# A change to a kernel

A Trainium2 kernel in raw Bass. Each change is traced through the code before it is run; then its result is given, and at the end why.

## The inputs

From the reference program:

~~~python
D_MODEL = 1024
BATCH = 1
SEQ = 512
DEPTH = 1
DEC_BATCH = 8
DEC_SEQ = 4
PAST_LEN = 4096
PAGE_SIZE = 128
MLA_HEADS = 8
QK_NOPE = 64
QK_ROPE = 32
V_HEAD = 64
Q_LORA = 256
KV_LORA = 128
FOX_HEADS = 8
FOX_HEAD_DIM = 64
FOX_W = FOX_HEADS * FOX_HEAD_DIM
MIX_WIDTH = MLA_HEADS * V_HEAD + FOX_W
IN_SIZES = (Q_LORA, KV_LORA, QK_ROPE, FOX_W, FOX_W, FOX_W, FOX_HEADS)
N_IN = sum(IN_SIZES)
IN_SPLITS = tuple(int(v) for v in np.cumsum(IN_SIZES)[:-1])
N_GROUPS = 4
EXPERTS_PER_GROUP = 8
TOP_K = 2
D_EXPERT = 256
Q_BLOCK = 128
ROPE_THETA = 10000.0
EPS = 1e-6
NEG = -1e30
MLA_SCALE = (QK_NOPE + QK_ROPE) ** -0.5
FOX_SCALE = FOX_HEAD_DIM ** -0.5
kernel_name = "hymba_mla_fox_hier_moe_step"
~~~

The reference program's inputs, by name, type and shape:

~~~text
x_prompt: float32 [1, 512, 1024]
x_sample: float32 [8, 4, 1024]
cache_mla_latent: float32 [320, 1, 128, 128]
cache_mla_krope: float32 [320, 1, 128, 32]
cache_fox_k: float32 [320, 1, 128, 8, 64]
cache_fox_v: float32 [320, 1, 128, 8, 64]
cache_fox_logf: float32 [320, 1, 128, 8]
page_table: int32 [8, 32]
c_prompt: float32 [1, 1024]
c_sample: float32 [8, 1024]
w_ada: float32 [1, 1024, 6144]
b_ada: float32 [1, 6144]
g_pre_mix: float32 [1, 1024]
g_post_mix: float32 [1, 1024]
g_pre_ffn: float32 [1, 1024]
g_post_ffn: float32 [1, 1024]
w_in: float32 [1, 1024, 1960]
b_forget: float32 [1, 8]
g_q_lora: float32 [1, 256]
g_kv_lora: float32 [1, 128]
w_uq: float32 [1, 256, 8, 96]
w_uk: float32 [1, 8, 128, 64]
w_uv: float32 [1, 8, 128, 64]
w_o: float32 [1, 1024, 1024]
w_group_router: float32 [1, 1024, 4]
b_group_router: float32 [1, 4]
w_expert_router: float32 [1, 1024, 4, 8]
b_expert_router: float32 [1, 4, 8]
w_gate: float32 [1, 4, 8, 1024, 256]
w_up: float32 [1, 4, 8, 1024, 256]
w_down: float32 [1, 4, 8, 256, 1024]
~~~

## The kernel

This version passes the check below. Parts that the changes do not touch are left out, as marked.

~~~python
from contextlib import ExitStack
import numpy as np
import concourse.bass as bass
from concourse import mybir
F32 = mybir.dt.float32
I32 = mybir.dt.int32
U32 = mybir.dt.uint32
ALU = mybir.AluOpType
ACT = mybir.ActivationFunctionType
AX = mybir.AxisListType
P = 128
D = 1024
KD = D // P
SEQ, NB, NS = 512, 8, 4
RS = NB * NS
PT = SEQ // P
NT = PT + 1
TOK = SEQ + RS
H = 8
QL, KL, R, NOPE, VH, FD = 256, 128, 32, 64, 64, 64
# ... lines 21 to 32 left out
KB = 1 - (CAP - TOK) // OB
OVER = 2 * TOK // (CAP + 1)
SLOTS = EXP * CAP + OVER * OB
EMPTY = 8192.0
EPS = 1e-6
NEG = -1e30
MLA_SCALE = (NOPE + R) ** -0.5
# ... lines 40 to 45 stand in the diff
        where[name] = (at, a.shape[1])
        at += a.shape[1]
        parts.append(a.astype(np.float32))
    return np.concatenate(parts, axis=1), where
def constants():
    p = np.arange(P)
# ... lines 52 to 55 left out
    tab["negtri"] = -1.0 * np.concatenate([p[:, None] <= p[None, :], np.ones((P, SEQ - P))], axis=1)
# ... lines 57 to 59 left out
    g, hh = p // HQ, (p % HQ) // NS
    tab["spread"] = np.concatenate(
        [(j[:, None] == CJ * c + g[None, :]) & (h[:, None] == hh[None, :]) for c in range(4)], axis=1)
    tab["mod32"] = (p[:, None] % HQ) == (p[None, :] % HQ)
    half = R // 2
    inv = np.power(np.float32(10000.0), (-np.arange(half, dtype=np.float32) / np.float32(half)))
    pos = np.zeros((P, NT), np.float32)
    pos[:, :PT] = (np.arange(SEQ).reshape(PT, P)).T
# ... lines 68 to 75 left out
    m = np.zeros((P, HQ))
# ... lines 77 to 79 left out
    m[:HQ] = np.tile(np.where(np.arange(NS)[None, :] <= (np.arange(HQ) % NS)[:, None], 0.0, NEG), (1, 2))
# ... lines 81 to 103 left out
    def bank(self, name):
        return self.at[name] % 2
# ... lines 106 to 113 left out
def layer(nc, a, o, cst, where, h2_rows, slot_rows, y_rows, cst2, where2):
    U = Units(LOOP_UNITS)
    with ExitStack() as ctx:
        ps = ctx.enter_context(nc.psum_tensor("ps", [P, 4096], F32))
        used = [0]
        def region(n):
            used[0] += n
            return ctx.enter_context(nc.sbuf_tensor(f"region{used[0]}", [P, n], F32))
# ... lines 122 to 126 left out
        def split(v, **k):
            (key, n), = k.items()
            return v.rearrange(f"p (a {key}) -> p a {key}", **k)
        s = {}
        def sem(name):
            if name not in s:
                s[name] = ctx.enter_context(nc.semaphore(name))
            return s[name]
        def bank(i, n=512):
            return ps[:, 512 * i:512 * i + n]
# ... lines 137 to 142 left out
        hT = split(sb(KD * TOK, HT0), b=TOK)
        G = sb(2 * D)
        modT = split(sb(4 * KD * 9), b=9)
# ... lines 146 to 166 left out
        bfg, brt = vec[:, QL + KL:QL + KL + H], vec[:, QL + KL + H:]
        st = sb(40)
        idx = sb(NB * (NC + 1) + 16)
        SCR = (region(52900 - used[0]), 0)
# ... lines 171 to 173 left out
        xn = [sb(D, plus(R2, 6144)), sb(D, plus(R2, 7168))]
# ... lines 175 to 216 left out
        qa_b, qr_b = lp(HQ), lp(HQ)
# ... lines 218 to 221 left out
        pnT = lp(2 * HQ)
        m2, mn, bia = lp(2), lp(2), lp(2)
        mx4 = vec[:, 0:2 * 160]
        sm, smn, rin = lp(2), lp(2), lp(2)
        Osb = lfT
        nm, psm, prc = lp(8), lp(8), lp(8)
        consts1 = lp(4)
        wo = split(sb(KD * D, SCR), b=D)
        gb = sb(D, plus(SCR, 8192))
# ... lines 231 to 236 stand in the diff
        rtmp = [sb(NT * 8, plus(rt0, 340 + 40 * i)) for i in range(8)]
        EW = plus(SCR, 15400)
        wgu = [split(sb(KD * 2 * F, at), b=2 * F) for at in (ZF0, QA0, SCR, plus(SCR, 6144))]
        wdn = [split(sb(2 * D, at), b=D) for at in (plus(ZF0, 4096), EW, plus(SCR, 4096), plus(SCR, 10240))]
        hg = [sb(D, plus(EW, 2048)), sb(D, plus(EW, 3072))]
        gu_s, act_s = sb(GW, plus(EW, 4096)), split(sb(2 * CAP, plus(EW, 4480)), b=CAP)
        actT = split(sb(2 * CAP, plus(EW, 4672)), b=CAP)
        hgT = split(sb(KD * CAP, HT0), b=CAP)
        ysb = [sb(D, plus(HT0, D)), sb(D, plus(HT0, 2 * D))]
        pair = [[sb(D, plus(SCR, D * (2 * t + j)) if t < PT else plus(ZF0, D * j)) for j in range(2)] for t in range(NT)]
        ysum = [sb(D, plus(ZF0, 4 * D)), sb(D, plus(ZF0, 5 * D))]
        qflat = qr.rearrange("p t n -> p (t n)")
        pick = [split(qflat[:, 160 * j:160 * j + 160], b=EXP) for j in range(2)]
        both, place, yplace, scr32 = [split(qflat[:, 160 * j:160 * j + 160], b=EXP) for j in range(2, 6)]
# ... lines 251 to 264 left out
        KIND_F, KIND_M = 0, 1
        block = ctx.enter_context(nc.Block())
        rows = [P] * PT + [RS]
# ... lines 268 to 272 left out
        def _(sp):
            sp.dma_start(ctab, cst).then_inc(sem("const_in"), 16)
            sp.dma_start(c9[0:1, :], a["c_prompt"]).then_inc(sem("c_in"), 16)
            sp.dma_start(c9[1:1 + NB, :], a["c_sample"]).then_inc(sem("c_in"), 16)
            w_ada = a["w_ada"][0].rearrange("(k p) n -> p k n", p=P)
            for n in range(12):
# ... lines 279 to 281 left out
                if n == 0:
                    sp.dma_start(b9[0:9, :], a["b_ada"].broadcast_to([9, 6 * D])).then_inc(sem("g_in"), 16)
                    for i, nme in enumerate(names):
                        sp.dma_start(g9[0:9, i, :], a[nme].broadcast_to([9, D])).then_inc(sem("g_in"), 16)
                    for ap, nme in ((gq, "g_q_lora"), (gkv, "g_kv_lora"), (bfg, "b_forget"), (brt[:, 0:NG], "b_group_router")):
                        sp.dma_start(ap, a[nme].broadcast_to([P, ap.shape[1]])).then_inc(sem("vec_in"), 16)
                    sp.dma_start(brt[:, NG:36], a["b_expert_router"].rearrange("l g e -> l (g e)").broadcast_to([P, 32])).then_inc(sem("vec_in"), 16)
                    sp.dma_start(x[:, 0:PT, :], a["x_prompt"][0].rearrange("(t p) n -> p t n", p=P)).then_inc(sem("rows_in"), 16)
                    sp.wait_ge(sem("x_zeroed"), 1)
# ... lines 291 to 302 left out
            sp.wait_ge(sem("modT"), 1)
# ... lines 304 to 317 left out
            for b in range(NB):
# ... lines 319 to 323 left out
            for i in range(4):
                sp.wait_ge(sem("fox_pv"), NC * (NB - 1) + 5 + i)
                sp.dma_start(wo[:, 2 * i:2 * i + 2, :], w_o[:, 2 * i:2 * i + 2, :]).then_inc(sem("wo_in"), 16)
# ... lines 327 to 330 left out
            sp.wait_ge(sem("mixT_a"), PT)
            sp.wait_ge(sem("mixT_d"), PT)
            sp.dma_start(x[:, 0:PT, :], a["x_prompt"][0].rearrange("(t p) n -> p t n", p=P)).then_inc(sem("rows_in"), 16)
            sp.wait_ge(sem("x_zeroed"), 2)
            sp.dma_start(x[0:RS, PT, :], a["x_sample"].rearrange("b s n -> (b s) n")).then_inc(sem("rows_in"), 16)
            sp.dma_start(wr[:, :, 0:NG], a["w_group_router"][0].rearrange("(k p) g -> p k g", p=P)).then_inc(sem("wr_in"), 16)
            sp.dma_start(wr[:, :, NG:36], a["w_expert_router"][0].rearrange("(k p) g e -> p k (g e)", p=P)).then_inc(sem("wr_in"), 16)
            wg = a["w_gate"].rearrange("l g e (k p) f -> (l g e) p k f", p=P)
            wu = a["w_up"].rearrange("l g e (k p) f -> (l g e) p k f", p=P)
            wd = a["w_down"].rearrange("l g e (k p) n -> (l g e) p k n", p=P)
            def load_expert(e, q, done):
                for src, dst in ((wg, wgu[q][:, :, 0:F]), (wu, wgu[q][:, :, F:2 * F]), (wd, wdn[q][:, :, :])):
                    sp.dma_start(dst, src[bass.ds(e, 1)].rearrange("e p k f -> (e p) k f")).then_inc(done, 16)
            for q in range(2):
# ... lines 345 to 355 stand in the diff
                    load_expert(4 * i + q, q, sem(f"ew_in{q}"))
            sp.wait_ge(sem("olist"), 1)
            flag = sp.value_load(olisti[0:1, OVER:OVER + 1], min_val=0, max_val=OVER)
            with sp.If(flag > 0):
                sp.wait_ge(sem("down"), EXP)
                for m in range(OVER):
# ... lines 362 to 364 left out
                    load_expert(e, 0, sem("ew_in0"))
                    for half in range(2):
                        n = 2 * m + half
                        if n:
                            sp.wait_ge(sem("y_over"), 16 * n)
                        at = EXP * CAP + OB * m + half * (OB - CAP)
# ... lines 371 to 373 left out
            for t in range(NT):
                if t >= 3:
                    sp.wait_ge(sem(f"pair_in{t % 3}"), 32)
                for j in range(2):
                    sp.dma_start(pair[t][j][0:rows[t], :], y_rows[j * TOK + t * P:j * TOK + t * P + rows[t], :]).then_inc(sem(f"pair_in{t % 3}"), 16)
            for t in range(NT):
                sp.wait_ge(sem("y_done"), t + 1)
                dst = o["y_prompt"][0, t * P:(t + 1) * P, :] if t < PT else o["y_sample"].rearrange("b s n -> (b s) n")
                sp.dma_start(dst, x[0:rows[t], t, :]).then_inc(sem("y_out"), 16)
            sp.wait_ge(sem("y_out"), 16 * NT)
        @block.gpsimd
        def _(pool):
            pool.memset(x[:, PT, :], 0.0).then_inc(sem("x_zeroed"), 1)
# ... lines 387 to 395 left out
            pool.tensor_scalar(basef, basef, float(QPP), C["quarter"], ALU.mult, ALU.add).then_inc(sem("idx"), 1)
# ... lines 397 to 400 left out
            for c in range(NC):
                pool.tensor_scalar(c_idx[:, c * NB:(c + 1) * NB], basef, float(NC), float(c), ALU.mult, ALU.add).then_inc(sem("idx"), 1)
# ... lines 403 to 405 left out
            pool.wait_ge(sem("modT"), 1)
# ... lines 407 to 418 left out
            for b in range(NB):
# ... lines 420 to 423 left out
                for n in range(2 * NC):
# ... lines 425 to 438 left out
                    gather(flat(slot[n % 4]), fk_rows if n < NC else fv_rows,
                           c_idx[:, c * NB + b:c * NB + b + 1], sem(f"slot{n % 4}"))
            pool.wait_ge(sem("mixT_d"), PT)
            pool.wait_ge(sem("mixT_a"), PT)
            pool.memset(x[:, PT, :], 0.0).then_inc(sem("x_zeroed"), 1)
            pool.wait_ge(sem("loop_done"), 3)
            for q in range(2):
                pool.memset(hg[q], 0.0).then_inc(sem("x_zeroed"), 1)
# ... lines 447 to 460 left out
            pool.tensor_scalar(tokf, tabf, float(TOK), -float(TOK), ALU.is_ge, ALU.mult).then_inc(sem("placei"), 1)
            pool.wait_ge(sem("placei"), 2)
            pool.tensor_tensor(tokf, tokf, tabf, ALU.add).then_inc(sem("placei"), 1)
# ... lines 464 to 467 left out
            pool.wait_ge(sem("x_zeroed"), 4)
            pool.wait_ge(sem("h2_out0"), 48)
            pool.wait_ge(sem("h2_out1"), 32)
# ... lines 471 to 491 left out
            with pool.If(flag > 0):
                for n in range(2 * OVER):
                    pool.wait_ge(sem("ocol_in"), 16 * (n + 1))
                    pool.tensor_scalar(otokf, ocolf, float(TOK), -float(TOK), ALU.is_ge, ALU.mult).then_inc(sem("placei"), 1)
                    pool.wait_ge(sem("placei"), 5 + 4 * n + 1)
                    pool.tensor_tensor(otokf, otokf, ocolf, ALU.add).then_inc(sem("placei"), 1)
# ... lines 498 to 508 left out
        def _(act):
            act.wait_ge(sem("c_in"), 32)
            act.activation(cs9[0:9, :], c9[0:9, :], ACT.Silu).then_inc(sem("cs"), 1)
            def norm_stats(v):
                for t in range(NT):
                    if t:
                        act.wait_ge(sem("sq"), NT * v + t)
                    act.activation(ps[:, 0:D], x[:, t, :], ACT.Square, accum_out=st[:, t:t + 1]).then_inc(sem("sq"), 1)
                act.wait_ge(sem("ms"), v + 1)
                act.activation(st[:, 0:NT], st[:, 0:NT], ACT.Sqrt).then_inc(sem("rt"), 1)
            def modulate(v):
                for t in range(PT):
                    act.wait_ge(sem("xn_used"), NT * v + t + 1)
# ... lines 522 to 527 stand in the diff
            norm_stats(0)
            act.wait_ge(sem("modT"), 1)
            modulate(0)
            for n in range(0, 20, 2):
                act.wait_ge(sem("z_ps"), n + 1)
                if n == 0:
                    act.wait_ge(sem("z_zero"), 2)
                i, t = n // NT, n % NT
                d = zdst(i, t)
                act.activation(d, bank(n % 4)[0:rows[t], 0:d.shape[1]], ACT.Copy).then_inc(sem("z_a"), 1)
            act.wait_ge(sem("z_d"), 10)
            act.wait_ge(sem("z_a"), 10)
            for t in range(NT):
                if t:
                    act.wait_ge(sem("lsq"), 2 * t)
                act.activation(bank(6, 256), zc[:, t, 0:QL], ACT.Square, accum_out=st[:, 10 + t:11 + t]).then_inc(sem("lsq"), 1)
                act.activation(bank(7, 128), zc[:, t, QL:QL + KL], ACT.Square, accum_out=st[:, 15 + t:16 + t]).then_inc(sem("lsq"), 1)
            act.wait_ge(sem("lms"), 2)
            act.activation(st[:, 10:20], st[:, 10:20], ACT.Sqrt).then_inc(sem("lrt"), 1)
            act.wait_ge(sem("forget_d"), 1)
            act.activation(tmp[1].rearrange("p a b -> p (a b)")[:, 0:NT * H], tmp[1].rearrange("p a b -> p (a b)")[:, 0:NT * H], ACT.Exp, scale=-1.0).then_inc(sem("forget_a"), 1)
# ... lines 549 to 552 left out
            for b in range(NB):
# ... lines 554 to 558 left out
                def k_copy(j):
# ... lines 560 to 563 left out
                    act.activation(kTs[:, (c % 2) * CJ + j % CJ, :], tb, ACT.Copy).then_inc(*took(("k", j)))
                def lat_copy(c):
                    tb = take(("lat", c))
                    act.wait_ge(sem("mla_scored"), b * NC + max(c - 1, 0))
                    act.activation(latTs[c % 2], tb, ACT.Copy).then_inc(*took(("lat", c)))
                def exps(k, dst):
                    act.wait_ge(sem(f"bias{k}"), b + 1)
                    act.wait_ge(sem("pv_done1"), b)
                    act.wait_ge(sem("pn_free"), b)
                    sc = MLA_SCALE if k == KIND_M else 1.0
                    act.activation(dst, ps[:, 1024 * k:1024 * k + 1024], ACT.Exp, bias=bia[:, k:k + 1], scale=sc,
                                   accum_out=sm[:, k:k + 1]).then_inc(sem(f"exp{k}"), 1)
                    act.activation(PN[0:HQ, NS * k:NS * k + NS], SN[0:HQ, k, :], ACT.Exp, bias=bia[0:HQ, k:k + 1],
                                   scale=sc, accum_out=smn[0:HQ, k:k + 1]).then_inc(sem(f"exp{k}"), 1)
                def p_exp(i):
# ... lines 579 to 582 left out
                    act.activation(Pp[i % 2][:, 0:n], bank(i % 2, n), ACT.Exp, bias=nm[:, i:i + 1],
                                   scale=MLA_SCALE if i % 2 == KIND_M else 1.0, accum_out=psm[:, i:i + 1]).then_inc(sem("p_exp"), 1)
                def pt_copy(m):
# ... lines 586 to 589 left out
                    act.activation(ptp[m % 2][:, 0:n], tb[:, 0:n], ACT.Copy).then_inc(*took(("pt", m)))
                def half_copy(name, dst, done):
                    tb = take(name)
                    act.wait_ge(sem(done), b)
                    act.activation(dst, tb, ACT.Copy).then_inc(*took(name))
                for j in range(0, NJ, 2):
                    k_copy(j)
                    if j == 8:
                        act.wait_ge(sem("p_scored"), 8 * b)
                        act.activation(qa_h, qabsT[:, bass.ds(b, 1), 0:SEQ].rearrange("p a n -> p (a n)"), ACT.Copy).then_inc(sem("p_staged"), 1)
                    if j == 12:
                        act.activation(fqk_h[:, :, 0:FD], zf[:, 0:PT, bass.ds(b * FD, FD)], ACT.Copy, scale=FOX_SCALE).then_inc(sem("p_staged"), 1)
                        act.activation(fqk_h[:, :, FD:2 * FD], zf[:, 0:PT, bass.ds(b * FD + FW, FD)], ACT.Copy).then_inc(sem("p_staged"), 1)
                    if j == 16:
                        act.activation(qr_h[:, :, :], qr[:, 0:PT, bass.ds(b * R, R)], ACT.Copy).then_inc(sem("p_staged"), 1)
# ... lines 605 to 607 left out
                act.activation(fqTa[0:FD, :], tb[0:FD, :], ACT.Copy).then_inc(sem("fq"), 1)
                act.activation(fkTa[0:FD, :], tb[FD:2 * FD, :], ACT.Copy).then_inc(*took("fqk"))
                lat_copy(4)
                tb = take("cv")
                act.activation(cv[:, :, :], split(tb[:, 0:PT * VH], b=VH), ACT.Copy).then_inc(*took("cv"))
# ... lines 613 to 626 left out
                p_exp(6)
                p_exp(7)
                pt_copy(6)
            act.wait_ge(sem("p_exp"), 8 * NB)
            act.wait_ge(sem("p_o"), 8 * NB)
            act.drain().then_inc(sem("loop_done"), 1)
# ... lines 633 to 660 stand in the diff
                    act.wait_ge(sem("a_ps"), n)
                act.activation(gu_s, bank(2, GW), ACT.Copy).then_inc(sem("gu_taken"), 1)
            def act_gate(n):
                act.wait_ge(sem("a_ps"), n + 1)
                if not (isinstance(n, int) and n == 0):
                    act.wait_ge(sem("a_taken"), n)
# ... lines 667 to 672 left out
            def y_main(dst):
                return act.activation(split(dst[0:CAP, 0:DW], b=DW // 2), split(ps[0:CAP, 2048:3072], b=512)[:, :, 0:DW // 2], ACT.Copy)
# ... lines 675 to 687 left out
            with act.If(flag > 0):
                act.wait_ge(sem("y_out1"), 16 * (EXP // 2))
                act.wait_ge(sem("y_out0"), 16 * (EXP // 2))
                for n in range(2 * OVER):
                    act.wait_ge(sem("gu"), EXP + n + 1)
                    act.activation(gu_s, bank(2, GW), ACT.Copy).then_inc(sem("gu_taken"), 1)
# ... lines 694 to 700 left out
            for t in range(NT):
                r = rows[t]
                act.wait_ge(sem("ysum"), t + 1)
                act.activation(pair[t][0][0:r, :], ysum[t % 2][0:r, :], ACT.Square, accum_out=st[0:r, 30 + t:31 + t]).then_inc(sem("row_sq"), 1)
                act.wait_ge(sem("row_ms"), NT + t + 1)
                act.activation(st[0:r, 30 + t:31 + t], st[0:r, 30 + t:31 + t], ACT.Sqrt).then_inc(sem("row_rt"), 1)
        @block.tensor
        def _(pe):
            def mm(out, l, r, start=True, stop=True):
                return pe.matmul(out, l, r, start=start, stop=stop, skip_group_check=True)
            def tr(out, in_):
                return pe.transpose(out, in_, ident[0:in_.shape[0], 0:in_.shape[0]])
# ... lines 713 to 731 left out
            def hbank(t):
                return ps[:, 2048 + (t % 2) * 1024:2048 + (t % 2) * 1024 + 1024]
            def norm_transpose(v, xb):
                for t in range(NT):
                    pe.wait_ge(sem("xn"), NT * v + t + 1)
                    if t >= 2:
                        pe.wait_ge(sem(f"hT_a{v}"), 4 * (t - 1))
                        pe.wait_ge(sem(f"hT_d{v}"), 4 * (t - 1))
                    r = rows[t]
                    for k in range(KD):
                        l = tr(hbank(t)[:, k * P:k * P + r], xb[t % 2][0:r, k * P:(k + 1) * P])
                    l.then_inc(sem("xn_used"), 1)
                pe.wait_ge(sem(f"hT_a{v}"), 4 * PT)
                pe.wait_ge(sem(f"hT_d{v}"), 4 * PT + 2)
            pe.wait_ge(sem("modT"), 1)
# ... lines 747 to 835 left out
            for b in range(NB):
# ... lines 837 to 923 left out
                def max_rows(k):
# ... lines 925 to 929 left out
                    tr(misc[0:1, 160:192], mn[0:HQ, k:k + 1]).then_inc(sem(f"mrow{k}"), 1)
# ... lines 931 to 1050 left out
                for j in range(NJ):
                    q = j % CJ
                    mm(O[HQ * q:HQ * q + HQ, P:2 * P], ptM[:, j * HQ:(j + 1) * HQ], lat[:, j, :], j < CJ, j >= NJ - CJ and q > 0)
                mm(O[0:HQ, P:2 * P], pnT[0:NS, HQ:2 * HQ], cnew[0:NS, :], False, True).then_inc(sem("pv_done1"), 1)
# ... lines 1055 to 1057 left out
                given("of", tr(tb[:, 0:P], Osb[:, 0:P]))
                tb = give("om")
                given("om", mm(tb[:, 0:HQ], Osb[:, P:2 * P], C["mod32"][:, 0:HQ]))
            pe.wait_ge(sem("p_o"), 8 * NB)
# ... lines 1062 to 1066 left out
            for t in range(PT):
                if t >= 2:
                    pe.wait_ge(sem("mixT_a"), t - 1)
                    pe.wait_ge(sem("mixT_d"), t - 1)
                for k in range(KD):
                    l = tr(bank(2 * (t % 2) + k // 4)[:, (k % 4) * P:(k % 4 + 1) * P], mixn[:, t, k * P:(k + 1) * P])
                    if k % 4 == 3:
                        l.then_inc(sem("mixT_ps"), 1)
            def gate_rows(v):
                for half in range(2):
                    mm(bank(4 + half), C["sel_prompt"][0:9, :], G[0:9, v * D + half * 512:v * D + half * 512 + 512])
                    l = mm(bank(6 + half)[0:RS, :], C["sel_sample"][0:9, :], G[0:9, v * D + half * 512:v * D + half * 512 + 512])
                l.then_inc(sem("gb_ps"), 1)
# ... lines 1080 to 1114 stand in the diff
                    w = C["negtri"][:, 0:P] if u == t else C["negtri"][:, P:2 * P]
                    l = mm(cnt_ps[:, t, :], w, both[:, u, :], u == 0, u == min(t, NT - 1))
            l.then_inc(sem("cnt_ps"), 1)
            pe.wait_ge(sem("routing"), 2)
            tr(bank(2)[:, 0:P], over).then_inc(sem("over_ps"), 1)
            pe.wait_ge(sem("routing"), 3)
# ... lines 1121 to 1125 left out
            def rows_T(q2):
                for k in range(KD):
                    l = tr(ps[:, k * P:(k + 1) * P], hg[q2][:, k * P:(k + 1) * P])
                return l
            def gate_up(q):
                for k in range(KD):
                    for g in range(SIDE):
                        mm(bank(2)[HQ * g:HQ * g + HQ, 0:GW], hgT[:, k, HQ * g:HQ * g + HQ], wgu[q][:, k, 0:GW], k == 0, k == KD - 1)
                    for g in range(SIDE):
                        l = mm(bank(2)[CAP:P, g * P:(g + 1) * P], hgT[:, k, HQ * g:HQ * g + HQ], wgu[q][:, k, GW:2 * F], k == 0 and g == 0, k == KD - 1)
                return l
            def act_T():
                for k in range(SIDE):
                    l = tr(bank(3)[:, k * P:(k + 1) * P], gu_s[:, k * P:(k + 1) * P])
                return l
            def down(q):
                def main(k, half):
                    for g in range(SIDE):
                        l = mm(bank(4 + half)[HQ * g:HQ * g + HQ, 0:DW // 2], actT[:, k, HQ * g:HQ * g + HQ],
# ... lines 1145 to 1166 left out
            def step(i, q, first=False, last=False):
                n = 4 * i + q
                pe.wait_ge(sem(f"ew_in{q}"), 48 * i + 48)
# ... lines 1170 to 1209 left out
        def _(dve):
            link = [0]
            def then(ins):
                link[0] += 1
                ins.then_inc(sem("dve_chain"), 1)
                dve.wait_ge(sem("dve_chain"), link[0])
            tt, ts, cp, stt = dve.tensor_tensor, dve.tensor_scalar, dve.tensor_copy, dve.scalar_tensor_tensor
            dve.wait_ge(sem("csT_ps"), 1)
            cp(csT[:, :, :], split(bank(4, KD * 16), b=16)[:, :, 0:9]).then_inc(sem("csT"), 1)
            dve.wait_ge(sem("g_in"), 80)
            for n in range(12):
                dve.wait_ge(sem("ring_used"), n + 1)
                tt(mod[0:9, n * 512:(n + 1) * 512], bank(6 + n % 2)[0:9, :], b9[0:9, n * 512:(n + 1) * 512], ALU.add).then_inc(sem("mod_taken"), 1)
            dve.wait_ge(sem("mod_taken"), 12)
            for v in range(2):
                m = mod[0:9, (3 * v + 1) * D:(3 * v + 2) * D]
                stt(m, m, 1.0, g9[0:9, 2 * v, :], ALU.add, ALU.mult).then_inc(sem("mod_rows"), 1)
# ... lines 1227 to 1229 left out
            cp(modT[:, :, :], split(bank(5), b=16)[:, :, 0:9]).then_inc(sem("modT"), 1)
            def hbank(t):
                return ps[:, 2048 + (t % 2) * 1024:2048 + (t % 2) * 1024 + 1024]
            def norm_modulate(v, xb):
                dve.wait_ge(sem("sq"), NT * v + NT)
                ts(st[:, 0:NT], st[:, 0:NT], 1.0 / D, EPS, ALU.mult, ALU.add).then_inc(sem("ms"), 1)
                dve.wait_ge(sem("rt"), v + 1)
                then(dve.reciprocal(st[:, 5:5 + NT], st[:, 0:NT]))
                if v == 0:
                    dve.wait_ge(sem("modT"), 1)
                for t in range(NT + 1):
                    if t < NT:
                        if t >= 2:
                            dve.wait_ge(sem("xn_used"), NT * v + t - 1)
                        ts(xb[t % 2], x[:, t, :], st[:, 5 + t:6 + t], None, ALU.mult).then_inc(sem("xn"), 1)
                    if t >= 1:
                        m = t - 1
                        dve.wait_ge(sem("xn_used"), NT * v + m + 1)
                        if m < PT:
                            for k in range(KD // 2, KD):
                                ts(hT[:, k, m * P:(m + 1) * P], hbank(m)[:, k * P:(k + 1) * P], modT[:, 16 * v + 8 + k, 0:1],
                                   modT[:, 16 * v + k, 0:1], ALU.mult, ALU.add).then_inc(sem(f"hT_d{v}"), 1)
                        else:
                            src = split(hbank(m), b=P)[:, :, 0:RS].rearrange("p k (b s) -> p k b s", s=NS)
                            dst = hT[:, :, SEQ:TOK].rearrange("p k (b s) -> p k b s", s=NS)
                            sh = modT[:, 16 * v:16 * v + 8, 1:9].unsqueeze(3).broadcast_to([P, KD, NB, NS])
                            sc = modT[:, 16 * v + 8:16 * v + 16, 1:9].unsqueeze(3).broadcast_to([P, KD, NB, NS])
                            tt(dst, src, sc, ALU.mult).then_inc(sem(f"hT_d{v}"), 1)
                            dve.wait_ge(sem(f"hT_d{v}"), 4 * PT + 1)
                            tt(dst, dst, sh, ALU.add).then_inc(sem(f"hT_d{v}"), 1)
            norm_modulate(0, xn)
            for n in range(1, 20, 2):
# ... lines 1262 to 1266 left out
                cp(d, bank(n % 4)[0:rows[t], 0:d.shape[1]]).then_inc(sem("z_d"), 1)
# ... lines 1268 to 1271 left out
            ts(st[:, 10:15], st[:, 10:15], 1.0 / QL, EPS, ALU.mult, ALU.add).then_inc(sem("lms"), 1)
# ... lines 1273 to 1362 left out
            for b in range(NB):
# ... lines 1364 to 1378 left out
                ts(diag[0:64, :, 0:4], fqTs[0:64, :, bass.ds(b * NS, NS)], FOX_SCALE, None, ALU.mult).then_inc(sem("q_staged"), 1)
                ts(diag[64:128, :, 4:8], fqTs[64:128, :, bass.ds(b * NS, NS)], FOX_SCALE, None, ALU.mult).then_inc(sem("q_staged"), 1)
                cp(split(qa_b, b=NS), qabsT[:, :, bass.ds(b * NS + SEQ, NS)]).then_inc(sem("q_staged"), 1)
# ... lines 1382 to 1385 left out
                tt(fkTa[64:64 + H, :], ncumT[64:64 + H, :], ident[64:64 + H, bass.ds(b + 64, 1)].broadcast_to([H, SEQ]), ALU.mult).then_inc(sem("fk_cum"), 1)
# ... lines 1387 to 1399 left out
                def max_all(k):
# ... lines 1401 to 1404 left out
                    cp(split(mx4[0:1, 160 * k:160 * k + P], b=HQ), mx.unsqueeze(1).broadcast_to([1, 4, HQ])).then_inc(sem(f"mx{k}"), 1)
                def bias(k):
                    dve.wait_ge(sem(f"bias_ps{k}"), b + 1)
                    cp(bia[:, k:k + 1], bank(7)[:, 352 + 2 * k:353 + 2 * k]).then_inc(sem(f"bias{k}"), 1)
                def p_largest(i):
                    qb, k = i // 2, i % 2
                    n = (qb + 1) * P
                    sc = bank(i % 2, n)
                    dve.wait_ge(sem("p_scored"), 8 * b + i + 1)
                    nxt(tt(sc[:, qb * P:n], sc[:, qb * P:n], C["causal"], ALU.add))
                    if k == KIND_F:
                        dve.tensor_reduce(nm[:, i:i + 1], sc, AX.X, ALU.max, negate=True).then_inc(sem("p_max"), 1)
                    else:
                        nxt(dve.tensor_reduce(nm[:, i:i + 1], sc, AX.X, ALU.max, negate=True))
                        ts(nm[:, i:i + 1], nm[:, i:i + 1], MLA_SCALE, None, ALU.mult).then_inc(sem("p_max"), 1)
# ... lines 1420 to 1438 left out
                cp(totrep[:, :, :], tot.unsqueeze(1).broadcast_to([P, 16, H])).then_inc(sem("tot"), 1)
# ... lines 1440 to 1451 left out
                dve.tensor_reduce(mn[0:HQ, :], SN[0:HQ, :, :], AX.X, ALU.max).then_inc(sem("mn"), 1)
# ... lines 1453 to 1456 left out
                dve.tensor_reduce(m2[:, 0:1], ps[:, 0:1024], AX.X, ALU.max).then_inc(sem("max0"), 1)
# ... lines 1458 to 1469 left out
                dve.tensor_reduce(m2[:, 1:2], ps[:, 1024:2048], AX.X, ALU.max).then_inc(sem("max1"), 1)
# ... lines 1471 to 1487 left out
                cp(pnT[0:NS, :], tb[0:NS, 0:2 * HQ]).then_inc(*took("pn"))
# ... lines 1489 to 1501 left out
                ts(Osb[:, 0:P], bank(6)[:, 0:P], rin[:, 0:1], None, ALU.mult).then_inc(sem("osb"), 1)
                ts(Osb[:, P:2 * P], bank(6)[:, P:2 * P], rin[:, 1:2], None, ALU.mult).then_inc(sem("osb"), 1)
                p_out(7)
                tb = take("of")
                for p in range(4):
                    for h2 in range(2):
                        at = HQ * p + (2 * p + h2) * NS
# ... lines 1509 to 1513 left out
                cp(olT[:, :, bass.ds(b * NS, NS)], split(tb[:, 0:HQ], b=NS)).then_inc(*took("om"))
                assert loc[0] == PER, loc[0]
            dve.wait_ge(sem("p_o"), 8 * NB)
# ... lines 1517 to 1519 left out
            cp(hT[:, 0:4, SEQ:TOK], split(bank(7)[:, 0:4 * RS], b=RS)).then_inc(sem("mixTs"), 1)
            cp(hT[:, 4:8, SEQ:TOK], mixTs[:, :, :]).then_inc(sem("mixTs"), 1)
            for t in range(PT):
                dve.wait_ge(sem("mixT_ps"), 2 * t + 2)
                cp(hT[:, 4:8, t * P:(t + 1) * P], split(bank(2 * (t % 2) + 1), b=P)).then_inc(sem("mixT_d"), 1)
            def gates(v):
                dve.wait_ge(sem("gb_ps"), v + 1)
                cp(gb, ps[:, 2048:3072]).then_inc(sem("gb"), 1)
                cp(gbs[0:RS, :], ps[0:RS, 3072:4096]).then_inc(sem("gb"), 1)
# ... lines 1529 to 1555 stand in the diff
            tt(ge, lg[:, :, 0:NG], v5.unsqueeze(2).broadcast_to([P, NT, NG]), ALU.subtract).then_inc(sem("router_d"), 1)
            dve.wait_ge(sem("router_a"), 1)
            gw = rtmp[0][:, 5:10]
            then(dve.tensor_reduce(v5, ge, AX.X, ALU.add))
            then(dve.reciprocal(gw, v5))
            then(tt(ge, ge, gw.unsqueeze(2).broadcast_to([P, NT, NG]), ALU.mult))
            then(dve.tensor_reduce(gw, ge, AX.X, ALU.max))
            def first_largest(hot, vals, top, n, scr):
                order = C["first8"][:, 0:n].unsqueeze(1).broadcast_to([P, NT, n])
                then(tt(hot, vals, top.unsqueeze(2).broadcast_to([P, NT, n]), ALU.is_equal))
                then(tt(hot, hot, order, ALU.mult))
                then(dve.tensor_reduce(scr, hot, AX.X, ALU.max))
                then(tt(hot, order, scr.unsqueeze(2).broadcast_to([P, NT, n]), ALU.is_equal))
# ... lines 1569 to 1573 left out
            l8 = lg[:, :, NG:36].rearrange("p t (g e) -> p t g e", g=NG)
            for g in range(NG):
                dst = es if g == 0 else t8
                then(tt(dst, l8[:, :, g, :], hotg[:, :, g:g + 1].broadcast_to([P, NT, NE]), ALU.mult))
                if g:
                    then(tt(es, es, t8, ALU.add))
            then(dve.tensor_reduce(v5, es, AX.X, ALU.max))
            tt(es, es, v5.unsqueeze(2).broadcast_to([P, NT, NE]), ALU.subtract).then_inc(sem("router_d"), 1)
# ... lines 1582 to 1601 left out
            tt(both[:, :, :], pick[0][:, :, :], pick[1][:, :, :], ALU.add).then_inc(sem("routing"), 1)
# ... lines 1603 to 1622 left out
            ts(osel, osel, C2["over_expert"], None, ALU.mult).then_inc(sem("routing"), 1)
# ... lines 1624 to 1628 left out
            dve.tensor_reduce(olistf[:, OVER:OVER + 1], over, AX.X, ALU.add).then_inc(sem("placed"), 1)
# ... lines 1630 to 1665 left out
            with dve.If(flag > 0):
                for n in range(2 * OVER):
# ... lines 1668 to 1670 left out
                    act_in().then_inc(sem("a_taken"), 1)
                    dve.wait_ge(sem("down"), EXP + n + 1)
                    if n:
                        dve.wait_ge(sem("y_over"), 16 * n)
                    else:
                        dve.wait_ge(sem("y_out0"), 16 * (EXP // 2))
# ... lines 1677 to 1694 stand in the diff
                tt(x[0:r, t, :], x[0:r, t, :], yt[0][0:r, :], ALU.add).then_inc(sem("y_done"), 1)
CHAIN_PER = 40
_INS = ["x_prompt", "x_sample", "cache_mla_latent", "cache_mla_krope", "cache_fox_k", "cache_fox_v", "cache_fox_logf",
        "page_table", "c_prompt", "c_sample", "w_ada", "b_ada", "g_pre_mix", "g_post_mix", "g_pre_ffn", "g_post_ffn",
        "w_in", "b_forget", "g_q_lora", "g_kv_lora", "w_uq", "w_uk", "w_uv", "w_o", "w_group_router", "b_group_router",
        "w_expert_router", "b_expert_router", "w_gate", "w_up", "w_down"]
_OUTS = [("y_prompt", (1, SEQ, D)), ("y_sample", (NB, NS, D)),
         ("p_ckv", (1, 1, SEQ, KL)), ("p_kr", (1, 1, SEQ, R)), ("p_fk", (1, 1, SEQ, H, FD)), ("p_fv", (1, 1, SEQ, H, FD)),
         ("p_lf", (1, 1, SEQ, H)),
         ("s_ckv", (NB, 1, NS, KL)), ("s_kr", (NB, 1, NS, R)), ("s_fk", (NB, 1, NS, H, FD)), ("s_fv", (NB, 1, NS, H, FD)),
         ("s_lf", (NB, 1, NS, H))]
def kernel(**inputs):
# ... lines 1707 to 1719 left out
    for i, (name, shape) in enumerate(_OUTS):
        outs[name] = nc.dram_tensor(f"out_{i}_dram", shape, _mybir.dt.float32, kind="ExternalOutput").ap()
    h2_rows = nc.dram_tensor("h2_rows", (TOK, D), _mybir.dt.float32, kind="Internal").ap()
    slot_rows = nc.dram_tensor("slot_rows", (SLOTS, 1), _mybir.dt.float32, kind="Internal").ap()
    y_rows = nc.dram_tensor("y_rows", (2 * TOK, D), _mybir.dt.float32, kind="Internal").ap()
# ... lines 1725 to 1730 left out
~~~

## The check

Each version is built for the chip and then run in the instruction-level simulator with its race detector on. The run must end, and the outputs must be finite and agree with the reference within bounds. A version can fail by a data race, a semaphore race, a deadlock, NaN or inf, wrong values, a read of memory that it has not written, or a refusal by the build. The simulator fills memory that was never written with NaN and refuses most reads of bytes that still belong to an earlier tile. The race detector takes semaphore waits and drains, with what follows from them, as order. Queue order serves between TensorE's matmuls and transposes, except in the row-tile case below; on another engine it does not order a compute instruction's write after an earlier compute instruction's read, whatever the distance. It also counts as data races, when nothing orders them, two engines on one PSUM bank and 32-partition quadrant, reads included; two matmuls from different row tiles of one tiling mode into one bank and quadrant; and two Pool instructions in which different Q7 cores both read or both write the same 16 partitions, the cores being counted from each operand's start partition. A wait on an engine's compute instruction covers its earlier compute instructions. Most reads of SBUF or PSUM bytes last written under another tensor's name are refused, padding included.

## Change 1, to the kernel above

~~~diff
--- before.py
+++ after.py
@@ -40,6 +40,8 @@
 FOX_SCALE = FD ** -0.5
 HQ = H * NS
 CIN = QL + KL + R + H
+ORDER = [PT] + list(range(PT))
+QD = D // 4
 def side_by_side(tab):
     at, where, parts = 0, {}, []
     for name, a in tab.items():
@@ -231,6 +233,7 @@
         gbs = sb(D, plus(SCR, 9216))
         yt = [sb(D, plus(SCR, 10240)), sb(D, plus(SCR, 11264))]
         xn2 = [sb(D, plus(SCR, 12288)), sb(D, plus(SCR, 13312))]
+        h2r = [xn2[0], xn2[1], yt[0], yt[1], gbs]
         wr = split(sb(KD * 36, plus(SCR, 14336)), b=36)
         rt0 = plus(SCR, 14336 + 288)
         lg = split(sb(NT * 36, rt0), b=36)
@@ -345,11 +348,12 @@
                 load_expert(q, q, sem(f"ew_in{q}"))
             for t in range(NT):
                 sp.wait_ge(sem("h2_a"), t + 1)
-                sp.wait_ge(sem("h2_d"), t + 1)
-                sp.dma_start(h2_rows[t * P:t * P + rows[t], :], xn2[t % 2][0:rows[t], :]).then_inc(sem(f"h2_out{t % 2}"), 16)
+                sp.dma_start(h2_rows[t * P:t * P + rows[t], :], h2r[t][0:rows[t], :]).then_inc(sem(f"h2_out{t % 2}"), 16)
             sp.wait_ge(sem("x1_done"), NT)
-            for q in range(2, 4):
-                load_expert(q, q, sem(f"ew_in{q}"))
+            load_expert(2, 2, sem("ew_in2"))
+            sp.wait_ge(sem("h2_out0"), 48)
+            sp.wait_ge(sem("h2_out1"), 32)
+            load_expert(3, 3, sem("ew_in3"))
             with sp.Fori(1, EXP // 4) as i:
                 for q in range(4):
                     sp.wait_ge(sem("down"), 4 * i + q - 3)
@@ -522,6 +526,12 @@
                     for k in range(KD // 2):
                         act.activation(hT[:, k, t * P:(t + 1) * P], hbank(t)[:, k * P:(k + 1) * P], ACT.Identity,
                                        bias=modT[:, 16 * v + k, 0:1], scale=modT[:, 16 * v + 8 + k, 0:1]).then_inc(sem(f"hT_a{v}"), 1)
+            def modulate_tile(i):
+                t = ORDER[i]
+                act.wait_ge(sem("xn_used"), NT + i + 1)
+                for k in range(KD // 2):
+                    act.activation(hT[:, k, t * P:(t + 1) * P], hbank(i)[:, k * P:(k + 1) * P], ACT.Identity,
+                                   bias=modT[:, 16 + k, 0:1], scale=modT[:, 24 + k, 0:1]).then_inc(sem("hT_a1"), 1)
             def hbank(t):
                 return ps[:, 2048 + (t % 2) * 1024:2048 + (t % 2) * 1024 + 1024]
             act.wait_ge(sem("rows_in"), 32)
@@ -633,28 +643,44 @@
             for t in range(PT):
                 act.wait_ge(sem("mixT_ps"), 2 * t + 1)
                 act.activation(hT[:, 0:4, t * P:(t + 1) * P], split(bank(2 * (t % 2)), b=P), ACT.Copy).then_inc(sem("mixT_a"), 1)
-            for t in range(NT):
+            for i, t in enumerate(ORDER):
                 r = rows[t]
-                act.wait_ge(sem("mixed"), t + 1)
-                if t:
-                    act.wait_ge(sem("x1_done"), t)
-                act.activation(yt[1][0:r, :], ps[0:r, (t % 2) * 1024:(t % 2) * 1024 + 1024], ACT.Square,
-                               accum_out=st[0:r, 20 + t:21 + t]).then_inc(sem("row_sq"), 1)
-                act.wait_ge(sem("row_ms"), t + 1)
+                act.wait_ge(sem("mixed"), i + 1)
+                if t == PT:
+                    act.wait_ge(sem("x_zeroed"), 4)
+                    for g in range(4):
+                        act.activation(hg[0][0:RS, QD * g:QD * g + QD], bank(0)[HQ * g:HQ * g + HQ, 0:QD], ACT.Copy).then_inc(sem("samp"), 1)
+                    act.wait_ge(sem("samp"), 4)
+                    src = hg[0][0:RS, :]
+                else:
+                    src = ps[:, (i % 2) * 1024:(i % 2) * 1024 + 1024]
+                    act.wait_ge(sem("sq"), NT + i)
+                act.activation(yt[1][0:r, :], src, ACT.Square, accum_out=st[0:r, 20 + t:21 + t]).then_inc(sem("row_sq"), 1)
+                act.wait_ge(sem("row_ms"), i + 1)
                 act.activation(st[0:r, 20 + t:21 + t], st[0:r, 20 + t:21 + t], ACT.Sqrt).then_inc(sem("row_rt"), 1)
-            act.wait_ge(sem("x1_done"), NT)
-            act.wait_ge(sem("mixed"), NT)
-            norm_stats(1)
-            modulate(1)
-            for t in range(NT):
+                if i >= 2:
+                    modulate_tile(i - 1)
+                act.wait_ge(sem("x1_done"), i + 1)
+                act.wait_ge(sem("row_sq"), i + 1)
+                act.activation(yt[1][0:r, :], x[0:r, t, :], ACT.Square, accum_out=st[0:r, t:t + 1]).then_inc(sem("sq"), 1)
+                act.wait_ge(sem("ms"), 2 + i)
+                act.activation(st[0:r, t:t + 1], st[0:r, t:t + 1], ACT.Sqrt).then_inc(sem("rt"), 1)
+            modulate_tile(NT - 1)
+            def h2_copy(t):
                 act.wait_ge(sem("h2_ps"), t + 1)
-                if t >= 2:
-                    act.wait_ge(sem(f"h2_out{t % 2}"), 16 * (t // 2))
-                act.activation(xn2[t % 2][0:rows[t], 0:512], hbank(t)[0:rows[t], 0:512], ACT.Copy).then_inc(sem("h2_a"), 1)
+                if t == 0:
+                    act.wait_ge(sem("xn_used"), 2 * NT)
+                    act.wait_ge(sem("sq"), 2 * NT)
+                    act.wait_ge(sem("x1_done"), NT)
+                act.activation(h2r[t][0:rows[t], :], hbank(t)[0:rows[t], :], ACT.Copy).then_inc(sem("h2_a"), 1)
+            h2_copy(0)
             act.wait_ge(sem("router_d"), 1)
             act.activation(rtmp[1][:, 0:NT * NG], rtmp[1][:, 0:NT * NG], ACT.Exp).then_inc(sem("router_a"), 1)
+            for t in range(1, 4):
+                h2_copy(t)
             act.wait_ge(sem("router_d"), 2)
             act.activation(rtmp[3], rtmp[3], ACT.Exp).then_inc(sem("router_a"), 1)
+            h2_copy(4)
             def act_step(n):
                 act.wait_ge(sem("gu"), n + 1)
                 if not (isinstance(n, int) and n == 0):
@@ -1080,35 +1106,67 @@
             pe.wait_ge(sem("mixTs"), 2)
             gate_rows(0)
             pe.wait_ge(sem("wo_in"), 64)
-            pe.wait_ge(sem("mixT_a"), PT)
-            pe.wait_ge(sem("mixT_d"), PT)
+            def project(i):
+                t = ORDER[i]
+                if i == 0:
+                    pe.wait_ge(sem("mixT_a"), PT)
+                    pe.wait_ge(sem("mixT_d"), PT)
+                if i >= 2:
+                    pe.wait_ge(sem("x1_done"), i - 1)
+                if t == PT:
+                    for k in range(KD):
+                        for g in range(4):
+                            l = mm(bank(0)[HQ * g:HQ * g + HQ, 0:QD], hT[:, k, SEQ:TOK], wo[:, k, QD * g:QD * g + QD], k == 0, k == KD - 1)
+                else:
+                    for half in range(2):
+                        for k in range(KD):
+                            l = mm(bank(2 * (i % 2) + half), hT[:, k, t * P:t * P + P], wo[:, k, half * 512:half * 512 + 512], k == 0, k == KD - 1)
+                l.then_inc(sem("mixed"), 1)
+            def transpose_in(i):
+                r = rows[ORDER[i]]
+                pe.wait_ge(sem("xn"), NT + i + 1)
+                if i >= 2:
+                    pe.wait_ge(sem("lg_d"), i - 1)
+                else:
+                    pe.wait_ge(sem("gb"), 2)
+                for k in range(KD):
+                    l = tr(hbank(i)[:, k * P:k * P + r], xn2[i % 2][0:r, k * P:(k + 1) * P])
+                l.then_inc(sem("xn_used"), 1)
+            def logits(i):
+                t = ORDER[i]
+                r = rows[t]
+                pe.wait_ge(sem("hT_a1"), 4 * i)
+                pe.wait_ge(sem("hT_d1"), 4 * i + 2)
+                for k in range(KD):
+                    l = mm(hbank(i)[0:r, 0:36], hT[:, k, t * P:t * P + r], wr[:, k, :], k == 0, k == KD - 1)
+                l.then_inc(sem("lg_ps"), 1)
+            project(0)
+            project(1)
+            transpose_in(0)
+            project(2)
+            transpose_in(1)
+            pe.wait_ge(sem("wr_in"), 32)
+            logits(0)
+            project(3)
+            transpose_in(2)
+            logits(1)
+            project(4)
+            transpose_in(3)
+            logits(2)
+            logits(3)
+            transpose_in(4)
+            logits(4)
             for t in range(NT):
                 r = rows[t]
-                if t >= 2:
-                    pe.wait_ge(sem("x1_done"), t - 1)
-                for half in range(2):
-                    for k in range(KD):
-                        l = mm(bank(2 * (t % 2) + half)[0:r, :], hT[:, k, t * P:t * P + r], wo[:, k, half * 512:half * 512 + 512], k == 0, k == KD - 1)
-                l.then_inc(sem("mixed"), 1)
-            pe.wait_ge(sem("x1_done"), NT)
-            norm_transpose(1, xn2)
-            pe.wait_ge(sem("wr_in"), 32)
-            for t in range(NT):
-                r = rows[t]
-                for k in range(KD):
-                    l = mm(bank(1)[0:r, t * 36:(t + 1) * 36], hT[:, k, t * P:t * P + r], wr[:, k, :], k == 0, k == KD - 1)
-            l.then_inc(sem("lg_ps"), 1)
-            for t in range(NT):
-                r = rows[t]
+                if t == 0:
+                    pe.wait_ge(sem("lg_d"), NT)
                 if t >= 2:
                     pe.wait_ge(sem("h2_a"), t - 1)
-                    pe.wait_ge(sem("h2_d"), t - 1)
                 for k in range(KD):
                     l = tr(hbank(t)[0:r, k * P:(k + 1) * P], hT[:, k, t * P:t * P + r])
                 l.then_inc(sem("h2_ps"), 1)
             pe.wait_ge(sem("routing"), 1)
             pe.wait_ge(sem("h2_a"), NT)
-            pe.wait_ge(sem("h2_d"), NT)
             cnt_ps = split(bank(3)[:, 0:(NT + 1) * EXP], b=EXP)
             for t in range(NT + 1):
                 for u in range(min(t + 1, NT)):
@@ -1529,27 +1587,52 @@
                 dve.wait_ge(sem("gb"), 2 * v + 2)
             gates(0)
             dve.wait_ge(sem("rows_in"), 64)
-            for t in range(NT):
+            then(dve.memset(lg[:, PT, :], 0.0))
+            def modulate_tile(i):
+                t = ORDER[i]
+                dve.wait_ge(sem("xn_used"), NT + i + 1)
+                if t < PT:
+                    for k in range(KD // 2, KD):
+                        ts(hT[:, k, t * P:(t + 1) * P], hbank(i)[:, k * P:(k + 1) * P], modT[:, 24 + k, 0:1],
+                           modT[:, 16 + k, 0:1], ALU.mult, ALU.add).then_inc(sem("hT_d1"), 1)
+                else:
+                    src = split(hbank(i), b=P)[:, :, 0:RS].rearrange("p k (b s) -> p k b s", s=NS)
+                    dst = hT[:, :, SEQ:TOK].rearrange("p k (b s) -> p k b s", s=NS)
+                    sh = modT[:, 16:24, 1:9].unsqueeze(3).broadcast_to([P, KD, NB, NS])
+                    sc = modT[:, 24:32, 1:9].unsqueeze(3).broadcast_to([P, KD, NB, NS])
+                    tt(dst, src, sc, ALU.mult).then_inc(sem("hT_d1"), 1)
+                    dve.wait_ge(sem("hT_d1"), 4 * i + 1)
+                    tt(dst, dst, sh, ALU.add).then_inc(sem("hT_d1"), 1)
+            def logits_out(i):
+                t = ORDER[i]
+                r = rows[t]
+                dve.wait_ge(sem("lg_ps"), i + 1)
+                tt(lg[0:r, t, :], hbank(i)[0:r, 0:36], brt[0:r, :], ALU.add).then_inc(sem("lg_d"), 1)
+            for i, t in enumerate(ORDER):
                 r = rows[t]
                 g = gb if t < PT else gbs
-                dve.wait_ge(sem("row_sq"), t + 1)
+                src = ps[:, (i % 2) * 1024:(i % 2) * 1024 + 1024] if t < PT else hg[0][0:RS, :]
+                dve.wait_ge(sem("row_sq"), i + 1)
                 ts(st[0:r, 20 + t:21 + t], st[0:r, 20 + t:21 + t], 1.0 / D, EPS, ALU.mult, ALU.add).then_inc(sem("row_ms"), 1)
-                dve.wait_ge(sem("row_rt"), t + 1)
+                dve.wait_ge(sem("row_rt"), i + 1)
                 then(dve.reciprocal(st[0:r, 25 + t:26 + t], st[0:r, 20 + t:21 + t]))
-                then(stt(yt[0][0:r, :], ps[0:r, (t % 2) * 1024:(t % 2) * 1024 + 1024], st[0:r, 25 + t:26 + t], g[0:r, :], ALU.mult, ALU.mult))
+                then(stt(yt[0][0:r, :], src, st[0:r, 25 + t:26 + t], g[0:r, :], ALU.mult, ALU.mult))
                 tt(x[0:r, t, :], x[0:r, t, :], yt[0][0:r, :], ALU.add).then_inc(sem("x1_done"), 1)
-            dve.wait_ge(sem("x1_done"), NT)
-            norm_modulate(1, xn2)
-            for t in range(NT):
-                dve.wait_ge(sem("h2_ps"), t + 1)
-                if t >= 2:
-                    dve.wait_ge(sem(f"h2_out{t % 2}"), 16 * (t // 2))
-                cp(xn2[t % 2][0:rows[t], 512:D], hbank(t)[0:rows[t], 512:D]).then_inc(sem("h2_d"), 1)
-            dve.wait_ge(sem("lg_ps"), 1)
-            then(dve.memset(lg[:, PT, :], 0.0))
-            then(cp(lg[:, 0:PT, :], split(bank(1)[:, 0:PT * 36], b=36)))
-            then(cp(lg[0:RS, PT, :], bank(1)[0:RS, PT * 36:NT * 36]))
-            then(tt(lg[:, :, :], lg[:, :, :], brt.unsqueeze(1).broadcast_to([P, NT, 36]), ALU.add))
+                if i >= 1:
+                    modulate_tile(i - 1)
+                if i >= 2:
+                    logits_out(i - 2)
+                dve.wait_ge(sem("sq"), NT + i + 1)
+                ts(st[0:r, t:t + 1], st[0:r, t:t + 1], 1.0 / D, EPS, ALU.mult, ALU.add).then_inc(sem("ms"), 1)
+                dve.wait_ge(sem("rt"), 2 + i)
+                then(dve.reciprocal(st[0:r, 5 + t:6 + t], st[0:r, t:t + 1]))
+                if i >= 2:
+                    dve.wait_ge(sem("xn_used"), NT + i - 1)
+                ts(xn2[i % 2][0:r, :], x[0:r, t, :], st[0:r, 5 + t:6 + t], None, ALU.mult).then_inc(sem("xn"), 1)
+            logits_out(NT - 2)
+            modulate_tile(NT - 1)
+            logits_out(NT - 1)
+            dve.wait_ge(sem("lg_d"), NT)
             v5 = rtmp[0][:, 0:NT]
             ge = split(rtmp[1][:, 0:NT * NG], b=NG)
             then(dve.tensor_reduce(v5, lg[:, :, 0:NG], AX.X, ALU.max))
@@ -1677,18 +1760,24 @@
                     y_sides(ysb[0]).then_inc(sem("y_taken"), 1)
                 dve.drain()
             gates(1)
-            for t in range(NT):
+            def combine(t):
                 r = rows[t]
-                g = gb if t < PT else gbs
                 dve.wait_ge(sem(f"pair_in{t % 3}"), 32 * (t // 3 + 1))
                 if t >= 2:
                     dve.wait_ge(sem("y_done"), t - 1)
                 then(ts(ysum[t % 2][0:r, :], pair[t][0][0:r, :], wsel[0:r, 0, t:t + 1], None, ALU.mult))
                 stt(ysum[t % 2][0:r, :], pair[t][1][0:r, :], wsel[0:r, 1, t:t + 1], ysum[t % 2][0:r, :], ALU.mult, ALU.add).then_inc(sem("ysum"), 1)
+            combine(0)
+            for t in range(NT):
+                r = rows[t]
+                g = gb if t < PT else gbs
                 dve.wait_ge(sem("row_sq"), NT + t + 1)
                 ts(st[0:r, 30 + t:31 + t], st[0:r, 30 + t:31 + t], 1.0 / D, EPS, ALU.mult, ALU.add).then_inc(sem("row_ms"), 1)
+                if t + 1 < NT:
+                    combine(t + 1)
                 dve.wait_ge(sem("row_rt"), NT + t + 1)
                 then(dve.reciprocal(st[0:r, 35 + t:36 + t], st[0:r, 30 + t:31 + t]))
+                dve.wait_ge(sem("ysum"), t + 1)
                 if t:
                     dve.wait_ge(sem("y_done"), t)
                 then(stt(yt[0][0:r, :], ysum[t % 2][0:r, :], st[0:r, 35 + t:36 + t], g[0:r, :], ALU.mult, ALU.mult))
~~~

### Trace

1. Hunks in order.
 - Constants: `ORDER` = [4,0,1,2,3], `QD` = 256.
 - `h2r`: five row buffers in SCR, at +12288, +13312, +10240, +11264 and +9216.
 - SP: the h2 stores wait on `h2_a` only. Expert 3's load now waits for `h2_out0` 48 and `h2_out1` 32.
 - ACT: `modulate_tile`, a per-tile loop over `ORDER`, staging of sample rows in `hg[0]`, new `samp`, and `h2_copy` over both banks.
 - PE: `project`, `transpose_in` and `logits` interleaved; logits go to `hbank(i)[0:r,0:36]`; new waits on `lg_d`.
 - DVE: a per-tile loop that mixes x1, modulation, logits and norms; `h2_d` is gone.
 - DVE tail: `combine(t + 1)` runs ahead of the finish of tile t.

2. Memory. `wgu[3]` covers SCR+6144..10240 (8·512 = 4096 words) and `wdn[3]` covers 10240..12288. They overlap `gbs` and both `yt`, now h2 sources. Can expert 3 overwrite a row that is still being stored? Stores t=0,2,4 give `h2_out0` 48 and t=1,3 give `h2_out1` 32, and SP waits for both totals. `load_expert(2, ...)` fills 0..6144, which only `wo` held, and `x1_done` NT follows the last `mixed`. No intermediate DMA count is used.

3. Sample projection, i=0, t=4. `mm(bank(0)[HQ*g:HQ*g+HQ, 0:QD], hT[:, k, SEQ:TOK], ...)` has K=128, M=32 and starts at partitions 0/32/64/96: four column tiles of one row tile. The first flag at k=0 clears only its own quadrant, as the Trainium skill's PSUM page states (bank × quadrants written), so interleaving g inside k is sound. Bank 0 was last read by ACT's mixT copies, and `mixT_a` PT is waited for.

4. `hg[0]` is SCR+15400+2048. Pool zeroes it; `x_zeroed` counts 1, 2, 3, 4 and ACT waits for 4, which also follows `loop_done` 3. ACT writes rows 0:32 in four column pieces, waits `samp` 4, then squares; DVE reads after `row_sq` 1. Does Pool's later gather race with these reads? Pool waits for all `h2_out`, whose stores follow `h2_a`, and the first h2 copy waits `x1_done` 5. Rows among 0:32 that the first gather into `hg[0]` leaves alone now hold finite values rather than zero. `wdn[1]` ends at EW+2048, just below `hg[0]`.

5. Counts. `sq` is 5 after the first norm, then 6..10. `ms` is 1, then 2..6, and ACT waits `2 + i`. `rt` matches. `xn_used` goes 5, then 6..10. `hT_a1` after ACT tile i is 4i, as the sample tile is DVE's alone; `hT_d1` is 2, 6, 10, 14, 18. `logits(i)` waits 4i and 4i+2: exact. At i=0 the wait for 0 passes at once. DVE's inner wait `4 * i + 1` is 1 for the sample.

6. PSUM 4..7. `transpose_in(0)` and `(1)` wait `gb` 2, so the gate rows have been read. `transpose_in(2)` reuses banks 4,5. Tile 0's modulation was finished before `logits(0)`, and `lg_d` 1 means DVE has read the logits. `transpose_in(3)` waits `lg_d` 2 and `(4)` waits 3. `logits(i)` overwrites bank 4 or 6 only after both modulation counts. The h2 transposes wait `lg_d` 5, then `h2_a` t-1.

7. PSUM 0..3. `project(2)` waits `x1_done` 1, `project(3)` 2, `project(4)` 3. DVE's last PSUM read at each i precedes its x1 add, and ACT's precedes `row_sq`. The count block in bank 3 follows `h2_a` NT, hence every x1.

8. Is there a wait cycle? PE: P0, P1, T0, P2, T1, L0, P3, T2, L1, P4, T3, L2, L3, T4, L4.
 - DVE i=0 gives x1 1 and xn 6.
 - i=1 gives x1 2; modulating tile 0 needs T0, which has xn 6; then xn 7.
 - i=2 needs `mixed` 3 (P2, x1 1). Modulating tile 1 needs T1; `logits_out(0)` needs L0, which needs `hT_d1` 2. ACT's tile 1 also needs only T1.
 - i=3 needs P4th = `project(3)`, behind L0 with x1 2. T2 needs xn 8 and `lg_d` 1; L1 needs `hT_a1` 4, given at ACT i=2.
 - i=4 needs `project(4)`, x1 3. T3 needs xn 9 and `lg_d` 2; L2 needs `hT_a1` 8, given at ACT i=3.
 - Tail: L3 needs 12 and 14, T4 needs xn 10 and `lg_d` 3, L4 needs 16 and 18.
 Every request is served by an earlier action.

9. hT overwritten too early? Tile t is rewritten after `xn_used` NT+i+1. T_i stands behind `project(i)` on PE, and that is the only projection reading tile t; later ones read other columns.

10. Same-engine hazards. ACT's `yt[1]`: the first square waits `sq` NT+i (i≥1), the second waits `row_sq` i+1, and h2 copy 3 stands behind `sq` 2·NT. DVE's `yt[0]` at trip i: `row_sq` i+1 comes after ACT's wait on `x1_done` i, so the prior add's read is ordered. `xn2[i % 2]` at i=2 waits `xn_used` 6, which is T0; at i=4 it waits 8, T2. The x read for xn follows `sq`, which ACT issues after `x1_done` i+1. Reciprocals go through `then`.

11. lg. The memset moves to before all tiles. `rows_in` 64 follows SP's waits on `mixT_a`, `mixT_d` and `x_zeroed` 2, so ACT's and Pool's loop work is over; the wait on `gb` covers DVE's own. `logits_out` writes rows 0:32 for the sample afterwards, with one PSUM and one SBUF input, and `lg_d` NT precedes the reduction. Rows 32..127 now hold 0 without the bias: finite ties, resolved by `first_largest`. How padding rows are masked lies in left-out lines; a mask needed for bias-only logits serves equally for zeros.

12. h2 copies. Copy 0 waits `xn_used` 10, `sq` 10 and `x1_done` 5, covering every reader and writer of `xn2`, `yt` and `gbs`. ACT's order is copy 0, exp, copies 1-3, exp, copy 4. PE's h2 t=4 needs `h2_a` 3, which precedes the second exp's wait. DVE's router waits only for ACT exps, so no cycle forms.

13. Tail. `combine(t+1)` waits `y_done` t, and trip t-1 has already given it. It overwrites `ysum[(t+1)%2]`, last read by ACT for t-1 (covered by `row_sq`) and by DVE (covered by `y_done` t). For t+1=3, `pair_in0` 64 is the full second pair. The last trip, t=4, skips `combine`. All `ysum` increments come from DVE in order, so no ambiguity arises.

14. Weighing: no fault was found. The riskiest new access is T_i with logits sharing `hbank(i)`, closed by `pe.wait_ge(sem("lg_d"), i - 1)` and the two hT waits; next is `hg[0]` as staging, closed by `x_zeroed` 4. The residual risk is in unseen lines, chiefly padding rows. The forecast is a pass.

Verdict before the run: it passes the check (chance of passing: 84 in 100).

### Result

The version passed the check. It also gave the right result on a Trainium2 chip.

## Why change 1 passed

A near version failed with a data race:

~~~text
PsumBankConflict: PSUM bank conflict (core 0): PE WRITE(ps) and the earlier Activation READ(ps) both use PSUM bank 0, partitions 0-31, and nothing orders them: the earlier instruction is Activation instruction #409 and engine PE is only synchronized with Activation instructions through #408.
Prior Instruction I-2799 : ACT Activation wait:S[mixT_ps]>=5 out=[dt.float32@region11665_set+256:[[4352, 128], [544, 4], [1, 128]]] in=[dt.float32@ps_set:[[4096, 128], [1, 512]], 0, 1, 0] func=ActivationFunctionType.Copy  update:S[mixT_a]++1
[cut]
~~~

From that version to this one:

~~~diff
--- before.py
+++ after.py
@@ -351,6 +351,8 @@
                 sp.dma_start(h2_rows[t * P:t * P + rows[t], :], h2r[t][0:rows[t], :]).then_inc(sem(f"h2_out{t % 2}"), 16)
             sp.wait_ge(sem("x1_done"), NT)
-            for q in range(2, 4):
-                load_expert(q, q, sem(f"ew_in{q}"))
+            load_expert(2, 2, sem("ew_in2"))
+            sp.wait_ge(sem("h2_out0"), 48)
+            sp.wait_ge(sem("h2_out1"), 32)
+            load_expert(3, 3, sem("ew_in3"))
             with sp.Fori(1, EXP // 4) as i:
                 for q in range(4):
@@ -1107,5 +1109,5 @@
             def project(i):
                 t = ORDER[i]
-                if i == 1:
+                if i == 0:
                     pe.wait_ge(sem("mixT_a"), PT)
                     pe.wait_ge(sem("mixT_d"), PT)
~~~

Change 1 projects the sample tile first. `project(0)` writes `bank(0)`, which ACT reads during the mix transposes: its copy for tile t reads `bank(2 * (t % 2))`, so bank 0 at t=0 and t=2. Before the projections, PE's transpose loop waits at most for `mixT_a` 2 (t=3), which covers the copies of tiles 0 and 1. The copy of tile 2 is covered by the wait for `mixT_a` PT, now inside `if i == 0:`.

The near version had `if i == 1:`, so `project(0)` could begin before that copy finished. Its message fits exactly: the ACT instruction waits `mixT_ps` >= 5, which is 2·2+1, writes at offset +256 (tile 2) and reads 512 columns from the start of `ps`. PE was synchronized only through #408, the copy before it. The named write is at partitions 0-31, likely the g=0 matmul of `project(0)`.

The first hunk between the versions mends a separate fault that this message does not report. The near version loaded expert 3 with no wait for the h2 stores, although `wgu[3]` and `wdn[3]` overlap `gbs` and both `yt`, from which rows 4, 2 and 3 of `h2r` are stored. The waits for `h2_out0` 48 and `h2_out1` 32 order that load after the stores. That hunk touches only SP's DMA loads, so it does not order PE after ACT's copy of tile 2; the changed `if` does.

The rule is in the checker's description and the message: two engines on one bank and quadrant need an order. The Trainium skill's PSUM page says that the chip raises a collision for such a pair, can return wrong read data, and does not stall. The near version on a chip: not run.

The trace in hindsight. The forecast was right. Step 3 decided it: it named the bank 0 reads by ACT's mixT copies and the wait for `mixT_a` PT, the place where the near version failed. Step 2 checked the other point on which the near version differs, expert 3's load over rows still being stored. Recounted: `hT_a1` 0, 4, 8, 12, 16 and `hT_d1` 2, 6, 10, 14, 18 match the waits of `logits(i)`; `transpose_in(2)` to `(4)` wait `lg_d` 1, 2, 3. The closing step ranked the shared `hbank(i)` as riskiest, while the tested near miss was at bank 0.

Step 11 rested on left-out lines for the masking of padding rows; the pass settles that doubt for the check's inputs, and the chip run gave the right result as well.

To carry over. When a change reorders tiles so that the first matmul writes a different partition range or layout of a PSUM bank, check that every other engine's last read of that bank is awaited before that first matmul, and count which increment covers the last reader.
